# A change to a kernel

A Trainium2 kernel in raw Bass. Each change is traced through the code before it is run; then its result is given, and at the end why.

## The inputs

From the reference program:

~~~python
D_MODEL = 1024
BATCH = 1
SEQ = 256
DEPTH = 1
LRU_HEADS = 8
LRU_WIDTH = D_MODEL // 2
LRU_HEAD_DIM = LRU_WIDTH // LRU_HEADS
LRU_CONV = 4
LRU_C = 8.0
ATTN_HEADS = 8
ATTN_WIDTH = D_MODEL // 2
HEAD_DIM = ATTN_WIDTH // ATTN_HEADS
MIX_WIDTH = LRU_WIDTH + ATTN_WIDTH
IN_WIDTH = 2 * LRU_WIDTH + 3 * ATTN_WIDTH
MOBA_BLOCK = 256
MOBA_TOPK = 3
Q_CHUNK = 32
D_FF = 2816
FFN_CONV = 3
EPS = 1e-6
kernel_name = 'hybrid_rglru_moba_convffn'
_drawn_inputs = setup_inputs
def setup_inputs(seed: int = 0) -> dict:
    key = jax.random.key(seed)
    ks = jax.random.split(key, 24)
    f32 = jnp.float32
    def nrm(k, shape, scale):
        return jax.random.normal(k, shape, f32) * scale
    def gain(k, n):
        return 1.0 + 0.05 * jax.random.normal(k, (DEPTH, n), f32)
    u = jax.random.uniform(ks[11], (DEPTH, LRU_WIDTH), f32, 0.9, 0.999)
    a_base = u ** (1.0 / LRU_C)
    return {
        'x': nrm(ks[0], (BATCH, SEQ, D_MODEL), 1.0),
        'mix_norm_g': gain(ks[1], D_MODEL),
        'w_in': nrm(ks[2], (DEPTH, D_MODEL, IN_WIDTH), D_MODEL ** -0.5),
        'lru_conv_w': nrm(ks[3], (DEPTH, LRU_CONV, LRU_WIDTH), LRU_CONV ** -0.5),
        'lru_conv_b': nrm(ks[4], (DEPTH, LRU_WIDTH), 0.02),
        'lru_w_a': nrm(ks[5], (DEPTH, LRU_HEADS, LRU_HEAD_DIM, LRU_HEAD_DIM), LRU_HEAD_DIM ** -0.5),
        'lru_b_a': nrm(ks[6], (DEPTH, LRU_WIDTH), 0.02),
        'lru_w_i': nrm(ks[7], (DEPTH, LRU_HEADS, LRU_HEAD_DIM, LRU_HEAD_DIM), LRU_HEAD_DIM ** -0.5),
        'lru_b_i': nrm(ks[8], (DEPTH, LRU_WIDTH), 0.02),
        'lru_lambda': jnp.log(a_base) - jnp.log1p(-a_base),
        'q_norm_g': gain(ks[9], HEAD_DIM),
        'k_norm_g': gain(ks[10], HEAD_DIM),
        'lru_out_g': gain(ks[12], LRU_WIDTH),
        'attn_out_g': gain(ks[13], ATTN_WIDTH),
        'w_out': nrm(ks[14], (DEPTH, MIX_WIDTH, D_MODEL), MIX_WIDTH ** -0.5),
        'ffn_norm_g': gain(ks[15], D_MODEL),
        'w_up': nrm(ks[16], (DEPTH, D_MODEL, 2 * D_FF), D_MODEL ** -0.5),
        'ffn_conv_w': nrm(ks[17], (DEPTH, FFN_CONV, 2 * D_FF), FFN_CONV ** -0.5),
        'ffn_conv_b': nrm(ks[18], (DEPTH, 2 * D_FF), 0.02),
        'w_down': nrm(ks[19], (DEPTH, D_FF, D_MODEL), D_FF ** -0.5),
    }
def setup_inputs(seed=0):
    import zlib
    import numpy as np
    out = dict(_drawn_inputs(seed))
    spreads = {}
    factors = {'lru_b_a': 21.553, 'lru_b_i': 8.0, 'ffn_conv_b': 4.836}
    for name, (base, spread) in spreads.items():
        noise = np.random.default_rng([zlib.crc32(name.encode()), seed]).standard_normal(out[name].shape)
        drawn = base * np.exp(spread * noise) if base else spread * noise
        out[name] = jnp.asarray(drawn.astype(out[name].dtype))
    for name, factor in factors.items():
        out[name] = (out[name] * factor).astype(out[name].dtype)
    return out
~~~

## The kernel

This version passes the check below. Parts that the changes do not touch are left out, as marked.

~~~python
from contextlib import ExitStack
import concourse.bass as bass
from concourse import mybir
F32 = mybir.dt.float32
F32R = mybir.dt.float32r
ACT = mybir.ActivationFunctionType
ALU = mybir.AluOpType
AX_X = mybir.AxisListType.X
P = 128
D_MODEL = 1024
SEQ = 256
LRU_WIDTH = 512
LRU_HEADS = 8
LRU_HEAD_DIM = LRU_WIDTH // LRU_HEADS
LRU_CONV = 4
LRU_C = 8.0
ATTN_WIDTH = 512
HEADS = 8
HEAD_DIM = ATTN_WIDTH // HEADS
# ... lines 20 to 22 left out
KC = D_MODEL // P
TT = SEQ // P
LC = LRU_WIDTH // P
STEPS = D_FF // P
# ... lines 27 to 37 stand in the diff
LOOP_UNITS = 3 * LOOP_STEPS
U_LOOP = U_FFN + 5
U_LAST = U_LOOP + LOOPS * LOOP_UNITS
UNITS = U_LAST + 1
DMAS = UNITS // 2
assert (STEPS - 2) % LOOP_STEPS == 0 and LOOP_UNITS % RING == 0 and LOOP_UNITS == 2 * RAW and UNITS % 2 == 0
MIX_G, CONV_W, CONV_B, B_A, B_I, LAMBDA = 0, 8, 24, 28, 32, 36
LRU_G, ATTN_G, FFN_G, Q_G, K_G = 40, 44, 48, 56, 57
FFN_W, FFN_B = 58, 58 + FFN_CONV * 2 * STEPS
N_PAR = FFN_B + 2 * STEPS
def build_layer(nc, x, stream, params, gates, out):
    with ExitStack() as ctx:
        def sb(name, shape, dt=F32):
            return ctx.enter_context(nc.sbuf_tensor(name, shape, dt))
        def sem(name):
            return ctx.enter_context(nc.semaphore(name))
        bank = [ctx.enter_context(nc.psum_tensor(f"bank{b}", [P, 512], F32)) for b in range(8)]
        raw = [sb(f"raw{r}", [P, 2 * UNIT]) for r in range(RAW)]
        w_hi = [sb(f"w_hi{r}", [P, UNIT], F32R) for r in range(RING)]
        w_lo = [sb(f"w_lo{r}", [P, UNIT], F32R) for r in range(RING)]
        x_tok = sb("x_tok", [P, TT, D_MODEL])
        h_hi = sb("h_hi", [P, KC, SEQ], F32R)
        h_lo = sb("h_lo", [P, KC, SEQ], F32R)
        mix_hi = sb("mix_hi", [P, KC, SEQ], F32R)
        mix_lo = sb("mix_lo", [P, KC, SEQ], F32R)
        xc = sb("xc", [P, LC, SEQ])
        gate_r = sb("gate_r", [P, LC, SEQ])
        gate_i = sb("gate_i", [P, LC, SEQ])
        decay = sb("decay", [P, LC, SEQ])
        tanh_a = sb("tanh_a", [P, LC, SEQ])
        ygate = sb("ygate", [P, LC, SEQ])
        qk_tok = sb("qk_tok", [P, 2 * TT, ATTN_WIDTH])
        q_T = sb("q_T", [P, LC, SEQ])
        k_T = sb("k_T", [P, LC, SEQ])
        v_tok = sb("v_tok", [P, TT, ATTN_WIDTH])
        p_T = sb("p_T", [P, HEADS, SCORES])
        act_hi = sb("act_hi", [P, 2, SEQ], F32R)
        act_lo = sb("act_lo", [P, 2, SEQ], F32R)
        neg_dist = sb("neg_dist", [P, SCORES])
        ident = sb("ident", [P, P])
        ones = sb("ones", [P, P])
        diag = sb("diag", [P, TT, P])
# ... lines 80 to 86 stand in the diff
        prod = [gate_i[:, j, :] for j in range(2)]
        y_attn = [q_T[:, :, :].rearrange("p c t -> p (c t)")[:, 0:512],
                  q_T[:, :, :].rearrange("p c t -> p (c t)")[:, 512:1024]]
        w_gate = p_T[:, 4:8, :].rearrange("p h s -> p (h s)")[:, 0:2 * LC * P].rearrange(
# ... lines 91 to 94 left out
        sq_tok = flat(p_T)[:, 2560:3072]
        eps = small[:, 0:1]
        x_ss, x_rms, x_rstd = small[:, 2:4], small[:, 4:6], small[:, 6:8]
        lam_u, lam_z, lam_z2, lam_s, log_c = (small[:, 8 + 4 * j:12 + 4 * j] for j in range(5))
        row_sum = small[:, 28:44].rearrange("p (h m) -> p h m", m=TT)
        neg_max = small[:, 44:60].rearrange("p (h m) -> p h m", m=TT)
        row_rec = small[:, 60:76].rearrange("p (h m) -> p h m", m=TT)
        q_scale = small[:, 76:80]
        y_rms, y_rstd = small[:, 80:82], small[:, 82:84]
# ... lines 104 to 107 left out
        qk_ss, qk_rms, qk_rstd = (small[:, 104 + 32 * j:136 + 32 * j].rearrange("p (g h) -> p g h", h=HEADS)
                                  for j in range(3))
        raw_landed = [sem(f"raw_landed{r}") for r in range(RAW)]
        x_landed = [sem(f"x_landed{m}") for m in range(TT)]
        par_landed, first_landed = sem("par_landed"), sem("first_landed")
        gates_landed = sem("gates_landed")
        out_stored = sem("out_stored")
        hi_done, lo_done, unit_used = sem("hi_done"), sem("lo_done"), sem("unit_used")
        consts = sem("consts")
# ... lines 117 to 123 stand in the diff
        gates_done, gates_read = sem("gates_done"), sem("gates_read")
        lam_exp, log_c_done = sem("lam_exp"), sem("log_c_done")
        decay_done, a2_done, one_m_a2, root_done = sem("decay_done"), sem("a2_done"), sem("one_m_a2"), sem("root_done")
# ... lines 127 to 133 stand in the diff
        scores, shifted, probs_done = sem("scores"), sem("shifted"), sem("probs_done")
        pT, pT_read = sem("pT"), sem("pT_read")
        o_done, attn_out, a_sq, a_rms_done, a_normed = (
            sem("o_done"), sem("attn_out"), sem("a_sq"), sem("a_rms_done"), sem("a_normed"))
        aT, aT_hi = sem("aT"), sem("aT_hi")
        wout_done, x2_done, f_sq, f_rms_done, f_rec, f_normed = (
            sem("wout_done"), sem("x2_done"), sem("f_sq"), sem("f_rms_done"), sem("f_rec"), sem("f_normed"))
        fT, fT_hi, fT_lo = sem("fT"), sem("fT_hi"), sem("fT_lo")
        up_base, conv_g_done, conv_v_done, gelu_done, act_ready = (
            sem("up_base"), sem("conv_g_done"), sem("conv_v_done"), sem("gelu_done"), sem("act_ready"))
        tap_g, tap_v, prod_done, act_hi_done = sem("tap_g"), sem("tap_v"), sem("prod_done"), sem("act_hi_done")
        chain = sem("chain")
        pool_chain = sem("pool_chain")
        down_done, final = sem("down_done"), sem("final")
        def raw_unit(u):
            return raw[(u // 2) % RAW][:, UNIT * (u % 2):UNIT * (u % 2 + 1)]
        def by_chunk(tile):
            return tile[:, :].rearrange("p (kc n) -> p kc n", kc=KC)
        def ffn_units(s):
            if s == 0:
# ... lines 154 to 165 stand in the diff
            return value if it is None else it * per + value
        block = ctx.enter_context(nc.Block())
        @block.sync
        def _(sp):
            x_t = x[0].rearrange("(m p) d -> m p d", p=P)
            for m in range(TT):
                sp.dma_start(x_tok[:, m, :], x_t[m]).then_inc(x_landed[m], 16)
            sp.dma_start(raw[0][:, 0:UNIT], stream[0, :, 0:UNIT]).then_inc(first_landed, 16)
            sp.dma_start(raw[0][:, UNIT:2 * UNIT], stream[0, :, UNIT:2 * UNIT]).then_inc(raw_landed[0], 16)
# ... lines 175 to 219 left out
        def _(act):
# ... lines 221 to 228 left out
            def his(*units):
                for u in units:
                    hi(u)
# ... lines 232 to 235 left out
            for m in range(TT):
# ... lines 237 to 240 left out
                act.activation(x_rms[:, m:m + 1], x_ss[:, m:m + 1], ACT.Sqrt, bias=eps,
                               scale=1.0 / D_MODEL).then_inc(x_rms_done, 1)
            act.wait_ge(x_rec, 1)
            act.activation(x_norm[0], x_tok[:, 0, :], ACT.Copy, scale=x_rstd[:, 0:1]).then_inc(x_normed, 1)
            his(0)
            act.wait_ge(par_landed, 16)
            for kc in range(KC):
# ... lines 248 to 364 stand in the diff
                    act.wait_ge(x2_done, 2 * m + n + 1)
                    if m or n:
                        act.wait_ge(f_sq, 2 * m + n)
                    act.activation(sq_tok, x_tok[:, m, 512 * n:512 * (n + 1)], ACT.Square,
                                   accum_out=f_ss[:, 2 * m + n:2 * m + n + 1]).then_inc(f_sq, 1)
                act.wait_ge(f_added, m + 1)
                act.activation(f_rms[:, m:m + 1], f_sum[:, m:m + 1], ACT.Sqrt, bias=eps,
                               scale=1.0 / D_MODEL).then_inc(f_rms_done, 1)
                act.wait_ge(f_rec, m + 1)
                act.activation(x_norm[m][:, 0:512], x_tok[:, m, 0:512], ACT.Copy,
                               scale=f_rstd[:, m:m + 1]).then_inc(f_normed, 1)
# ... lines 376 to 407 left out
        def _(dve):
            links = [0]
            def link(ins):
                links[0] += 1
# ... lines 412 to 418 stand in the diff
                for u in units:
                    lo(u)
            def make_diag(rms, rstd, m, done):
                link(dve.reciprocal(rstd[:, m:m + 1], rms[:, m:m + 1]))
                dve.tensor_scalar(diag[:, m, :], ident[:, :], rstd[:, m:m + 1], None, ALU.mult).then_inc(done, 1)
# ... lines 424 to 426 left out
            for m in range(TT):
                dve.wait_ge(x_rms_done, m + 1)
                dve.reciprocal(x_rstd[:, m:m + 1], x_rms[:, m:m + 1]).then_inc(x_rec, 1)
            dve.wait_ge(x_rec, TT)
            dve.tensor_scalar(x_norm[1], x_tok[:, 1, :], x_rstd[:, 1:2], None, ALU.mult).then_inc(x_normed, 1)
            los(0)
            for kc in range(KC):
# ... lines 434 to 443 stand in the diff
            link(dve.tensor_tensor(lam_z, lam_u, lam_z2, ALU.mult))
            link(dve.tensor_tensor(lam_z2, lam_z, lam_z, ALU.mult))
            link(dve.tensor_scalar(lam_s, lam_z2, 1.0 / 17, None, ALU.mult))
            for k in range(7, 0, -1):
                link(dve.scalar_tensor_tensor(lam_s, lam_s, 1.0 / (2 * k + 1), lam_z2, ALU.add, ALU.mult))
            link(dve.scalar_tensor_tensor(lam_s, lam_s, 1.0, lam_z, ALU.add, ALU.mult))
# ... lines 450 to 563 stand in the diff
                    half = slice(512 * n, 512 * (n + 1))
                    if m == TT - 1 and n == 1:
# ... lines 566 to 572 stand in the diff
                                  ALU.add).then_inc(f_added, 1)
                dve.wait_ge(f_rms_done, m + 1)
                dve.reciprocal(f_rstd[:, m:m + 1], f_rms[:, m:m + 1]).then_inc(f_rec, 1)
                dve.wait_ge(f_rec, m + 1)
                dve.tensor_scalar(x_norm[m][:, 512:1024], x_tok[:, m, 512:1024], f_rstd[:, m:m + 1], None,
                                  ALU.mult).then_inc(f_normed, 1)
            for kc in range(KC):
                if kc % 2 == 0:
                    dve.wait_ge(fT_hi, kc + 2)
# ... lines 582 to 619 left out
            ffn_taps(STEPS - 1, 1, tap_v, conv_v_done)
            ffn_act(STEPS - 1)
            for m in range(TT):
# ... lines 623 to 629 stand in the diff
            def three(acc, lhs_hi, lhs_lo, rhs_hi, rhs_lo, first, last):
                pe.matmul(acc, lhs_hi, rhs_hi, start=first, stop=False)
                pe.matmul(acc, lhs_hi, rhs_lo, start=False, stop=False)
                return pe.matmul(acc, lhs_lo, rhs_hi, start=False, stop=last)
            def split(u, it=None):
                pe.wait_ge(lo_done, at_pass(it, LOOP_UNITS, u + 1))
            def cols_unit(u, acc, h_ready=None, it=None):
                split(u, it)
                whi, wlo = by_chunk(w_hi[u % RING]), by_chunk(w_lo[u % RING])
                for kc in range(KC):
                    if h_ready is not None:
                        pe.wait_ge(h_ready, kc + 1)
# ... lines 642 to 651 stand in the diff
                                    w_hi[u % RING][:, cols], w_lo[u % RING][:, cols], kc == 0, kc == KC - 1)
                ins.then_inc(unit_used, 1)
            def down_like(u, banks, m, lhs_hi, lhs_lo, first, last):
                tok = slice(P * m, P * (m + 1))
                return [three(banks[2 * m + n][:, :], lhs_hi[:, tok], lhs_lo[:, tok],
                              w_hi[u % RING][:, 512 * n:512 * (n + 1)], w_lo[u % RING][:, 512 * n:512 * (n + 1)],
                              first, last) for n in range(2)]
            pe.wait_ge(consts, 2)
            pe.wait_ge(x_normed, TT)
            for kc in range(KC):
# ... lines 662 to 688 stand in the diff
                if h == 0:
                    pe.wait_ge(qkT_read, LC)
# ... lines 691 to 742 stand in the diff
                for m in range(TT):
                    ins = out_unit(u, m)[-1]
# ... lines 745 to 763 stand in the diff
                pe.wait_ge(f_normed, 2 * m + 2)
                for kc in range(KC):
                    ins = pe.transpose(f_at(kc)[:, P * m:P * (m + 1)], x_norm[m][:, P * kc:P * (kc + 1)], ident[:, :])
                    if m == TT - 1 and kc % 2 == 1:
                        ins.then_inc(fT, 1)
            for m in range(TT):
# ... lines 770 to 777 stand in the diff
                    if m == 0 and j == KC - 1:
                        second.then_inc(wout_done, 1)
                    elif m == 1:
                        second.then_inc(unit_used, 1)
# ... lines 782 to 784 left out
            def ffn_up(s, it=None):
                for which, u in enumerate(ffn_units(s)[0:2]):
                    if s >= 2:
                        pe.wait_ge((conv_g_done, conv_v_done)[which], at_pass(it, LOOP_STEPS, s - 1))
                    cols_unit(u, up_bank(s, which)[:, 0:SEQ], fT_lo if s == 0 and which == 0 else None, it)
            def ffn_down(s, u, it=None):
# ... lines 791 to 797 stand in the diff
                            end.then_inc(down_done, 1)
                if s < STEPS - 1:
                    ends[-1].then_inc(unit_used, 1)
# ... lines 801 to 809 left out
def lay_out(v, np):
    def by_channels(w, col, width, n):
        part = w[:, col:col + width].reshape(KC, P, n, P)
        return part.transpose(2, 1, 0, 3).reshape(n, P, UNIT)
# ... lines 814 to 816 left out
    w_in, w_up = v["w_in"][0], v["w_up"][0]
    gate_units = by_channels(w_up, 0, D_FF, STEPS)
    value_units = by_channels(w_up, D_FF, D_FF, STEPS)
    down_units = by_rows(v["w_down"][0], STEPS)
    ffn = [gate_units[0], value_units[0]]
    for s in range(1, STEPS):
# ... lines 823 to 831 stand in the diff
        np.stack(ffn)])
    stream = units.reshape(DMAS, 2, P, UNIT).transpose(0, 2, 1, 3).reshape(DMAS, P, 2 * UNIT)
    rows = [v["mix_norm_g"], v["lru_conv_w"], v["lru_conv_b"], v["lru_b_a"], v["lru_b_i"], v["lru_lambda"],
# ... lines 835 to 838 left out
    for g, w in enumerate((v["lru_w_a"][0], v["lru_w_i"][0])):
        for h in range(LRU_HEADS):
            at = LRU_HEAD_DIM * (h % 2)
# ... lines 842 to 859 left out
~~~

## The check

Each version is built for the chip and then run in the instruction-level simulator with its race detector on. The run must end, and the outputs must be finite and agree with the reference within bounds. A version can fail by a data race, a semaphore race, a deadlock, NaN or inf, wrong values, a read of memory that it has not written, or a refusal by the build. The simulator fills memory that was never written with NaN and refuses most reads of bytes that still belong to an earlier tile.

## Change 1, to the kernel above

~~~diff
--- before.py
+++ after.py
@@ -27,11 +27,13 @@
 UNIT = 1024
 RAW = 6
 RING = 6
+P_SLOTS = 5
 MASKED = -3.0e38
 KEYS = [P, 2 * P]
 KEY_AT = [0, P]
 SCORES = sum(KEYS)
-U_X, U_Q, U_K, U_Y, U_V, U_O = 0, 4, 8, 12, 16, 20
+U_Q, U_K, U_X, U_Y, U_V, U_O = 0, 4, 8, 12, 16, 20
+VECTOR_HI = range(18, 23)
 U_FFN = 28
 LOOP_STEPS = 4
 LOOPS = (STEPS - 2) // LOOP_STEPS
@@ -80,7 +82,7 @@
         par = sb("par", [P, N_PAR])
         small = sb("small", [P, 200])
         probs = [qk_tok[:, :, :].rearrange("p a b -> p (a b)")[:, SCORES * j:SCORES * (j + 1)]
-                 for j in range(4)]
+                 for j in range(P_SLOTS)]
         conv_g = [xc[:, j, :] for j in range(2)]
         conv_v = [xc[:, 2 + j, :] for j in range(2)]
         gelu_g = [gate_r[:, j, :] for j in range(2)]
@@ -117,7 +119,7 @@
         dist_done = sem("dist_done")
         warm, x_normed = sem("warm"), sem("x_normed")
         x_sq, x_sq_1 = sem("x_sq"), sem("x_sq_1")
-        q_scale_done, f_added = sem("q_scale_done"), sem("f_added")
+        own_hi, q_scale_done, f_added = sem("own_hi"), sem("q_scale_done"), sem("f_added")
         x_rms_done, x_rec = sem("x_rms_done"), sem("x_rec")
         xT, hT_hi, hT_lo = sem("xT"), sem("hT_hi"), sem("hT_lo")
         conv_base, conv_done = sem("conv_base"), sem("conv_done")
@@ -127,7 +129,7 @@
         lru_in, scan_done = sem("lru_in"), sem("scan_done")
         ygate_done, y_done, y_sq = sem("ygate_done"), sem("y_done"), sem("y_sq")
         y_sum, y_rms_done, y_diag, y_bc = sem("y_sum"), sem("y_rms_done"), sem("y_diag"), sem("y_bc")
-        y_scaled, mix_ready = sem("y_scaled"), sem("mix_ready")
+        mix_ready = sem("mix_ready")
         qk_sq, qk_sum, qk_rms_done, qk_norm = sem("qk_sq"), sem("qk_sum"), sem("qk_rms_done"), sem("qk_norm")
         qkT, qkT_read = sem("qkT"), sem("qkT_read")
         v_ready = sem("v_ready")
@@ -154,12 +156,18 @@
                 return [U_FFN, U_FFN + 1]
             return [U_FFN + 3 * s - 1 + k for k in range(3)]
         def up_bank(s, which):
-            return bank[(0, 1, 4, 5)[2 * (s % 2) + which]]
-        DOWN = (2, 3, 6, 7)
-        O_ACC = (0, 1, 4, 5)
-        QK_T = (2, 3, 4, 5)
+            return bank[(0, 1, 6, 7)[2 * (s % 2) + which]]
+        Q_ACC, K_ACC, X_ACC = bank[0:2], bank[2:4], bank[4:8]
+        Y_ACC, V_ACC = bank[2:4], bank[4:6]
+        QK_T = bank[0:4]
+        S_BANK, P_BANK = bank[0:2], bank[6:8]
+        Y_NORM, O_BANK, A_T = bank[3], bank[2:4], bank[4:6]
+        O_ACC = (bank[0], bank[1], bank[6], bank[7])
+        DOWN = (bank[4], bank[5], bank[2], bank[3])
+        def hi_count(u):
+            return u + 1 - sum(v <= u for v in VECTOR_HI)
         def f_at(kc):
-            return bank[DOWN[kc // 2]][:, SEQ * (kc % 2):SEQ * (kc % 2 + 1)]
+            return DOWN[kc // 2][:, SEQ * (kc % 2):SEQ * (kc % 2 + 1)]
         def slope(h):
             return 2.0 ** (-8.0 * (h + 1) / HEADS)
         def at_pass(it, per, value):
@@ -248,117 +256,112 @@
                 act.wait_ge(xT, kc + 1)
                 act.activation(h_hi[:, kc, :], bank[kc][:, 0:SEQ], ACT.Copy,
                                scale=par[:, MIX_G + kc:MIX_G + kc + 1]).then_inc(hT_hi, 1)
+                if kc == 3:
+                    his(1)
+            his(2, 3, 4, 5, 6, 7, 8)
+            def squares(g, acc, last_unit):
+                act.wait_ge(unit_used, last_unit + 1)
+                if g >= 1:
+                    act.wait_ge(qk_sum, g)
+                act.activation(sq_tok, acc[:, :], ACT.Square).then_inc(qk_sq, 1)
+            def roots(g):
+                act.wait_ge(qk_sum, g + TT)
+                act.activation(qk_rms[:, g:g + TT, :], qk_ss[:, g:g + TT, :], ACT.Sqrt, bias=eps,
+                               scale=1.0 / HEAD_DIM).then_inc(qk_rms_done, 1)
+            def conv_first(c):
+                act.wait_ge(unit_used, U_X + c + 1)
+                w3 = CONV_W + (LRU_CONV - 1) * LC + c
+                act.activation(xc[:, c, :], X_ACC[c][:, 0:SEQ], ACT.Identity, bias=par[:, CONV_B + c:CONV_B + c + 1],
+                               scale=par[:, w3:w3 + 1]).then_inc(conv_base, 1)
+            def exps(h):
+                act.wait_ge(shifted, h + 1)
+                for m in range(TT):
+                    part = slice(KEY_AT[m], KEY_AT[m] + KEYS[m])
+                    act.activation(probs[h % P_SLOTS][:, part], probs[h % P_SLOTS][:, part], ACT.Exp, scale=-1.0,
+                                   bias=neg_max[:, h, m:m + 1],
+                                   accum_out=row_sum[:, h, m:m + 1]).then_inc(probs_done, 1)
+            def p_out(h):
+                act.wait_ge(pT, h + 1)
+                act.activation(p_T[:, h, :], P_BANK[h % 2][:, 0:SCORES], ACT.Copy).then_inc(pT_read, 1)
+            squares(0, Q_ACC[0], U_K - 1)
+            squares(1, Q_ACC[1], U_K - 1)
+            roots(0)
+            his(9, 10, 11, 12)
+            squares(2, K_ACC[0], U_X - 1)
+            squares(3, K_ACC[1], U_X - 1)
+            roots(2)
+            his(13, 14)
+            conv_first(0)
+            his(15)
+            conv_first(1)
+            act.wait_ge(q_scale_done, 1)
+            for c in range(LC):
+                act.wait_ge(qkT, c + 1)
+                act.activation(q_T[:, c, :], QK_T[c][:, 0:SEQ], ACT.Copy, scale=q_scale[:, c:c + 1])
+                act.activation(k_T[:, c, :], QK_T[c][:, SEQ:2 * SEQ], ACT.Copy,
+                               scale=par[:, K_G:K_G + 1]).then_inc(qkT_read, 1)
+            his(16)
             act.activation(lam_z, par[:, LAMBDA:LAMBDA + LC], ACT.Abs).then_inc(lam_exp, 1)
-            his(1)
+            conv_first(2)
             act.wait_ge(lam_exp, 1)
             act.activation(lam_u, lam_z, ACT.Exp, scale=-1.0).then_inc(lam_exp, 1)
-            his(2, 3)
-            for c in range(LC):
-                act.wait_ge(unit_used, U_X + c + 1)
-                w3 = CONV_W + (LRU_CONV - 1) * LC + c
-                act.activation(xc[:, c, :], bank[c][:, 0:SEQ], ACT.Identity, bias=par[:, CONV_B + c:CONV_B + c + 1],
-                               scale=par[:, w3:w3 + 1]).then_inc(conv_base, 1)
-                his(U_Q + c)
-            his(8)
-            def squares(m, u, b):
-                act.wait_ge(unit_used, u)
-                if m >= 1:
-                    act.wait_ge(qk_sum, m)
-                act.activation(sq_tok, bank[b][:, :], ACT.Square).then_inc(qk_sq, 1)
-            squares(0, U_K, 4)
-            his(9)
-            squares(1, U_K, 5)
+            exps(0)
+            exps(1)
+            his(17)
+            conv_first(3)
+            exps(2)
+            exps(3)
             for c in range(LC):
                 act.wait_ge(gates_done, c + 1)
-                act.activation(gate_r[:, c, :], bank[c][:, 0:SEQ], ACT.Sigmoid,
+                act.activation(gate_r[:, c, :], X_ACC[c][:, 0:SEQ], ACT.Sigmoid,
                                bias=par[:, B_A + c:B_A + c + 1])
-                act.activation(gate_i[:, c, :], bank[c][:, SEQ:2 * SEQ], ACT.Sigmoid,
+                act.activation(gate_i[:, c, :], X_ACC[c][:, SEQ:2 * SEQ], ACT.Sigmoid,
                                bias=par[:, B_I + c:B_I + c + 1]).then_inc(gates_read, 1)
-                if c == 1:
-                    his(10)
-            his(11)
+            exps(4)
             act.wait_ge(log_c_done, 1)
             act.wait_ge(gates_read, LC)
             for c in range(LC):
                 act.activation(decay[:, c, :], gate_r[:, c, :], ACT.Exp, scale=log_c[:, c:c + 1])
                 act.activation(tanh_a[:, c, :], gate_r[:, c, :], ACT.Tanh,
                                scale=log_c[:, c:c + 1]).then_inc(decay_done, 1)
-            his(12)
             act.wait_ge(decay_done, LC)
             act.activation(flat(gate_r), flat(decay), ACT.Square).then_inc(a2_done, 1)
-            squares(2, U_Y, 6)
-            his(13)
-            squares(3, U_Y, 7)
-            act.wait_ge(qk_sum, 4)
-            act.activation(qk_rms, qk_ss, ACT.Sqrt, bias=eps, scale=1.0 / HEAD_DIM).then_inc(qk_rms_done, 1)
+            p_out(0)
+            p_out(1)
+            exps(5)
+            exps(6)
+            exps(7)
             act.wait_ge(one_m_a2, 1)
             act.activation(flat(tanh_a), flat(tanh_a), ACT.Sqrt, scale=-1.0).then_inc(root_done, 1)
-            his(14, 15)
-            act.wait_ge(q_scale_done, 1)
-            for c in range(LC):
-                act.wait_ge(qkT, c + 1)
-                act.activation(q_T[:, c, :], bank[QK_T[c]][:, 0:SEQ], ACT.Copy, scale=q_scale[:, c:c + 1])
-                act.activation(k_T[:, c, :], bank[QK_T[c]][:, SEQ:2 * SEQ], ACT.Copy,
-                               scale=par[:, K_G:K_G + 1]).then_inc(qkT_read, 1)
-                if c == 1:
-                    his(16)
-            his(17)
+            p_out(2)
+            p_out(3)
             for j in range(2):
                 act.wait_ge(unit_used, U_Y + 2 * j + 2)
-                act.activation(ygate[:, 2 * j:2 * j + 2, :], bank[j][:, :].rearrange("p (c t) -> p c t", c=2),
+                act.activation(ygate[:, 2 * j:2 * j + 2, :], Y_ACC[j][:, :].rearrange("p (c t) -> p c t", c=2),
                                ACT.Gelu_apprx_tanh).then_inc(ygate_done, 1)
-            def exps(h):
-                act.wait_ge(shifted, h + 1)
-                for m in range(TT):
-                    part = slice(KEY_AT[m], KEY_AT[m] + KEYS[m])
-                    act.activation(probs[h % 4][:, part], probs[h % 4][:, part], ACT.Exp, scale=-1.0,
-                                   bias=neg_max[:, h, m:m + 1],
-                                   accum_out=row_sum[:, h, m:m + 1]).then_inc(probs_done, 1)
-            def p_out(h):
-                act.wait_ge(pT, h + 1)
-                act.activation(p_T[:, h, :], bank[2 + h % 2][:, 0:SCORES], ACT.Copy).then_inc(pT_read, 1)
-            exps(0)
-            exps(1)
-            his(18)
+            for h in range(4, HEADS):
+                p_out(h)
             act.wait_ge(y_done, 1)
             act.activation(flat(xc), flat(ygate), ACT.Square).then_inc(y_sq, 1)
-            his(19)
-            p_out(0)
-            p_out(1)
-            exps(2)
-            exps(3)
-            his(20)
-            p_out(2)
-            p_out(3)
-            exps(4)
-            exps(5)
-            his(21)
-            p_out(4)
-            p_out(5)
-            his(22)
-            exps(6)
-            exps(7)
+            his(23, 24)
             act.wait_ge(y_sum, 1)
-            act.activation(y_rms, bank[2][:, 0:TT], ACT.Sqrt, bias=eps, scale=1.0 / LRU_WIDTH).then_inc(y_rms_done, 1)
-            his(23)
-            p_out(6)
-            p_out(7)
+            act.activation(y_rms, Y_NORM[:, 0:TT], ACT.Sqrt, bias=eps, scale=1.0 / LRU_WIDTH).then_inc(y_rms_done, 1)
+            his(25)
             for m in range(TT):
                 act.wait_ge(unit_used, U_O)
-                act.activation(v_tok[:, m, :], bank[6 + m][:, :], ACT.Copy).then_inc(v_ready, 1)
-            his(24)
+                act.activation(v_tok[:, m, :], V_ACC[m][:, :], ACT.Copy).then_inc(v_ready, 1)
+            his(26)
             for m in range(TT):
                 act.wait_ge(attn_out, m + 1)
                 act.activation(sq_tok, y_attn[m], ACT.Square, accum_out=a_ss[:, m:m + 1]).then_inc(a_sq, 1)
                 act.wait_ge(a_sq, m + 1)
                 act.activation(a_rms[:, m:m + 1], a_ss[:, m:m + 1], ACT.Sqrt, bias=eps,
                                scale=1.0 / ATTN_WIDTH).then_inc(a_rms_done, 1)
-            his(25)
+            his(27)
             for c in range(LC):
                 act.wait_ge(aT, c // 2 + 1)
-                act.activation(mix_hi[:, LC + c, :], bank[2 + c // 2][:, SEQ * (c % 2):SEQ * (c % 2 + 1)], ACT.Copy,
+                act.activation(mix_hi[:, LC + c, :], A_T[c // 2][:, SEQ * (c % 2):SEQ * (c % 2 + 1)], ACT.Copy,
                                scale=par[:, ATTN_G + c:ATTN_G + c + 1]).then_inc(aT_hi, 1)
-            his(26, 27)
             for m in range(TT):
                 hi(U_FFN + m)
                 for n in range(2):
@@ -412,7 +415,13 @@
                 ins.then_inc(chain, 1)
                 dve.wait_ge(chain, links[0])
             def lo(u, it=None):
-                dve.wait_ge(hi_done, at_pass(it, LOOP_UNITS, u + 1))
+                if u in VECTOR_HI:
+                    dve.wait_ge(raw_landed[(u // 2) % RAW], 16 * (u // 2 // RAW + 1))
+                    dve.wait_ge(unit_used, u - RING + 1)
+                    dve.tensor_copy(w_hi[u % RING][:, :], raw_unit(u)).then_inc(own_hi, 1)
+                    dve.wait_ge(own_hi, u - VECTOR_HI[0] + 1)
+                else:
+                    dve.wait_ge(hi_done, at_pass(it, LOOP_UNITS, hi_count(u)))
                 dve.tensor_tensor(w_lo[u % RING][:, :], raw_unit(u), w_hi[u % RING][:, :].bitcast(F32),
                                   ALU.subtract).then_inc(lo_done, 1)
             def los(*units):
@@ -434,10 +443,65 @@
                 dve.wait_ge(hT_hi, kc + 1)
                 dve.scalar_tensor_tensor(h_lo[:, kc, :], bank[kc][:, 0:SEQ], par[:, MIX_G + kc:MIX_G + kc + 1],
                                          h_hi[:, kc, :].bitcast(F32), ALU.mult, ALU.subtract).then_inc(hT_lo, 1)
-            los(1)
+                if kc == 3:
+                    los(1)
+            los(2, 3)
             dve.wait_ge(dist_done, TT + HEADS)
             dve.tensor_scalar(q_scale, q_scale, par[:, Q_G:Q_G + 1], None, ALU.mult).then_inc(q_scale_done, 1)
-            los(2)
+            los(4, 5, 6, 7, 8)
+            def head_sums(g):
+                dve.wait_ge(qk_sq, g + 1)
+                dve.tensor_reduce(qk_ss[:, g, :], sq_tok.rearrange("p (h d) -> p h d", h=HEADS), AX_X,
+                                  ALU.add).then_inc(qk_sum, 1)
+            def head_norms(g, acc):
+                dve.wait_ge(qk_rms_done, g // TT + 1)
+                link(dve.reciprocal(qk_rstd[:, g:g + TT, :], qk_rms[:, g:g + TT, :]))
+                for m in range(TT):
+                    dve.tensor_tensor(qk_tok[:, g + m, :].rearrange("p (h d) -> p h d", h=HEADS),
+                                      acc[m][:, :].rearrange("p (h d) -> p h d", h=HEADS),
+                                      qk_rstd[:, g + m, :].unsqueeze(2).to_broadcast([P, HEADS, HEAD_DIM]),
+                                      ALU.mult).then_inc(qk_norm, 1)
+            def conv_rest(c):
+                dve.wait_ge(conv_base, c + 1)
+                for back in range(1, LRU_CONV):
+                    col = CONV_W + (LRU_CONV - 1 - back) * LC + c
+                    tap = dve.scalar_tensor_tensor(xc[:, c, back:SEQ], X_ACC[c][:, 0:SEQ - back],
+                                                   par[:, col:col + 1], xc[:, c, back:SEQ], ALU.mult, ALU.add)
+                    if back < LRU_CONV - 1:
+                        link(tap)
+                tap.then_inc(conv_done, 1)
+            def shift(h):
+                dve.wait_ge(scores, h + 1)
+                if h == 0:
+                    dve.wait_ge(dist_done, TT)
+                if h >= P_SLOTS:
+                    dve.wait_ge(pT, h - P_SLOTS + 1)
+                for m in range(TT):
+                    part = slice(KEY_AT[m], KEY_AT[m] + KEYS[m])
+                    ins = dve.tensor_tensor_reduce(probs[h % P_SLOTS][:, part], S_BANK[h % 2][:, part],
+                                                   neg_dist[:, part], -slope(h), 3.4e38, ALU.add, ALU.min,
+                                                   neg_max[:, h, m:m + 1])
+                ins.then_inc(shifted, 1)
+            head_sums(0)
+            head_sums(1)
+            head_norms(0, Q_ACC)
+            los(9, 10, 11, 12)
+            head_sums(2)
+            head_sums(3)
+            head_norms(2, K_ACC)
+            los(13)
+            conv_rest(0)
+            los(14)
+            conv_rest(1)
+            los(15)
+            shift(0)
+            shift(1)
+            conv_rest(2)
+            los(16)
+            shift(2)
+            shift(3)
+            conv_rest(3)
+            los(17)
             dve.wait_ge(lam_exp, 2)
             link(dve.tensor_scalar(lam_z, lam_u, 2.0, None, ALU.add))
             link(dve.reciprocal(lam_z2, lam_z))
@@ -450,114 +514,63 @@
             link(dve.tensor_scalar(lam_p, par[:, LAMBDA:LAMBDA + LC], -1.0, 0.0, ALU.mult, ALU.max))
             link(dve.scalar_tensor_tensor(lam_p, lam_s, 2.0, lam_p, ALU.mult, ALU.add))
             dve.tensor_scalar(log_c, lam_p, -LRU_C, None, ALU.mult).then_inc(log_c_done, 1)
-            los(3)
-            for c in range(LC):
-                dve.wait_ge(conv_base, c + 1)
-                for back in range(1, LRU_CONV):
-                    col = CONV_W + (LRU_CONV - 1 - back) * LC + c
-                    tap = dve.scalar_tensor_tensor(xc[:, c, back:SEQ], bank[c][:, 0:SEQ - back], par[:, col:col + 1],
-                                                   xc[:, c, back:SEQ], ALU.mult, ALU.add)
-                    if back < LRU_CONV - 1:
-                        link(tap)
-                tap.then_inc(conv_done, 1)
-                los(U_Q + c)
-            def head_sums(g):
-                dve.wait_ge(qk_sq, g + 1)
-                dve.tensor_reduce(qk_ss[:, g, :], sq_tok.rearrange("p (h d) -> p h d", h=HEADS), AX_X,
-                                  ALU.add).then_inc(qk_sum, 1)
-            los(8)
-            head_sums(0)
-            los(9)
-            head_sums(1)
-            los(10)
+            shift(4)
+            los(18)
             dve.wait_ge(gates_read, LC)
             dve.wait_ge(conv_done, LC)
             dve.tensor_tensor(flat(gate_i), flat(gate_i), flat(xc), ALU.mult).then_inc(lru_in, 1)
-            los(11, 12)
+            los(19)
             dve.wait_ge(a2_done, 1)
             dve.scalar_tensor_tensor(flat(tanh_a), flat(gate_r), 1.0, flat(tanh_a), ALU.add,
                                      ALU.mult).then_inc(one_m_a2, 1)
-            head_sums(2)
-            los(13)
-            head_sums(3)
-            dve.wait_ge(qk_rms_done, 1)
-            link(dve.reciprocal(qk_rstd, qk_rms))
-            for g in range(2 * TT):
-                dve.tensor_tensor(qk_tok[:, g, :].rearrange("p (h d) -> p h d", h=HEADS),
-                                  bank[4 + g][:, :].rearrange("p (h d) -> p h d", h=HEADS),
-                                  qk_rstd[:, g, :].unsqueeze(2).to_broadcast([P, HEADS, HEAD_DIM]),
-                                  ALU.mult).then_inc(qk_norm, 1)
-            los(14)
+            shift(5)
+            shift(6)
+            shift(7)
+            los(20)
             dve.wait_ge(root_done, 1)
             dve.wait_ge(lru_in, 1)
             link(dve.tensor_tensor(flat(gate_r), flat(tanh_a), flat(gate_i), ALU.mult))
-            los(15)
             for c in range(LC):
                 dve.tensor_tensor_scan(tanh_a[:, c, :], decay[:, c, :], gate_r[:, c, :], 0.0, ALU.mult,
                                        ALU.add).then_inc(scan_done, 1)
-            los(16, 17)
+            los(21)
             dve.wait_ge(ygate_done, 2)
             dve.wait_ge(scan_done, LC)
             dve.tensor_tensor(flat(ygate), flat(tanh_a), flat(ygate), ALU.mult).then_inc(y_done, 1)
-            def shift(h):
-                dve.wait_ge(scores, h + 1)
-                if h == 0:
-                    dve.wait_ge(dist_done, TT)
-                if h >= 4:
-                    dve.wait_ge(pT, h - 3)
-                for m in range(TT):
-                    part = slice(KEY_AT[m], KEY_AT[m] + KEYS[m])
-                    ins = dve.tensor_tensor_reduce(probs[h % 4][:, part], bank[4 + h % 2][:, part], neg_dist[:, part],
-                                                   -slope(h), 3.4e38, ALU.add, ALU.min, neg_max[:, h, m:m + 1])
-                ins.then_inc(shifted, 1)
-            shift(0)
-            shift(1)
-            los(18)
-            shift(2)
-            shift(3)
-            los(19)
-            shift(4)
-            shift(5)
-            los(20)
-            shift(6)
-            shift(7)
-            los(21)
+            los(22, 23, 24)
             dve.wait_ge(consts, 2)
             dve.wait_ge(y_rms_done, 1)
             for m in range(TT):
                 make_diag(y_rms, y_rstd, m, y_diag)
-            los(22)
+            los(25)
             dve.wait_ge(y_bc, 1)
             for c in range(LC):
-                dve.scalar_tensor_tensor(decay[:, c, :], ygate[:, c, :], par[:, LRU_G + c:LRU_G + c + 1],
-                                         bank[2][:, SEQ:2 * SEQ], ALU.mult, ALU.mult).then_inc(y_scaled, 1)
-            dve.wait_ge(y_scaled, LC)
-            link(dve.tensor_copy(mix_hi[:, 0:LC, :], decay[:, :, :]))
-            dve.tensor_tensor(mix_lo[:, 0:LC, :], decay[:, :, :], mix_hi[:, 0:LC, :].bitcast(F32),
-                              ALU.subtract).then_inc(mix_ready, 1)
-            los(23)
+                link(dve.scalar_tensor_tensor(decay[:, c, :], ygate[:, c, :], par[:, LRU_G + c:LRU_G + c + 1],
+                                              Y_NORM[:, SEQ:2 * SEQ], ALU.mult, ALU.mult))
+                link(dve.tensor_copy(mix_hi[:, c, :], decay[:, c, :]))
+                dve.tensor_tensor(mix_lo[:, c, :], decay[:, c, :], mix_hi[:, c, :].bitcast(F32),
+                                  ALU.subtract).then_inc(mix_ready, 1)
             dve.wait_ge(probs_done, HEADS * TT)
             link(dve.reciprocal(row_rec, row_sum))
-            los(24)
+            los(26)
             dve.wait_ge(o_done, 1)
             for m in range(TT):
                 dve.tensor_tensor(y_attn[m].rearrange("p (h d) -> p h d", h=HEADS),
-                                  bank[6 + m][:, :].rearrange("p (h d) -> p h d", h=HEADS),
+                                  O_BANK[m][:, :].rearrange("p (h d) -> p h d", h=HEADS),
                                   row_rec[:, :, m:m + 1].to_broadcast([P, HEADS, HEAD_DIM]),
                                   ALU.mult).then_inc(attn_out, 1)
             for m in range(TT):
                 dve.wait_ge(a_rms_done, m + 1)
                 link(dve.reciprocal(a_rstd[:, m:m + 1], a_rms[:, m:m + 1]))
                 dve.tensor_scalar(y_attn[m], y_attn[m], a_rstd[:, m:m + 1], None, ALU.mult).then_inc(a_normed, 1)
-            los(25)
+            los(27)
             for j in range(2):
                 dve.wait_ge(aT_hi, 2 * j + 2)
                 for c in (2 * j, 2 * j + 1):
-                    dve.scalar_tensor_tensor(mix_lo[:, LC + c, :], bank[2 + j][:, SEQ * (c % 2):SEQ * (c % 2 + 1)],
+                    dve.scalar_tensor_tensor(mix_lo[:, LC + c, :], A_T[j][:, SEQ * (c % 2):SEQ * (c % 2 + 1)],
                                              par[:, ATTN_G + c:ATTN_G + c + 1],
                                              mix_hi[:, LC + c, :].bitcast(F32),
                                              ALU.mult, ALU.subtract).then_inc(mix_ready, 1)
-            los(26, 27)
             for m in range(TT):
                 lo(U_FFN + m)
                 for n in range(2):
@@ -566,7 +579,7 @@
                         dve.wait_ge(unit_used, U_FFN)
                     else:
                         dve.wait_ge(wout_done, 2 * m + n + 1)
-                    dve.tensor_tensor(x_tok[:, m, half], x_tok[:, m, half], bank[O_ACC[2 * m + n]][:, :],
+                    dve.tensor_tensor(x_tok[:, m, half], x_tok[:, m, half], O_ACC[2 * m + n][:, :],
                                       ALU.add).then_inc(x2_done, 1)
                 dve.wait_ge(f_sq, 2 * m + 2)
                 dve.tensor_tensor(f_sum[:, m:m + 1], f_ss[:, 2 * m:2 * m + 1], f_ss[:, 2 * m + 1:2 * m + 2],
@@ -623,7 +636,7 @@
                 for n in range(2):
                     half = slice(512 * n, 512 * (n + 1))
                     dve.wait_ge(down_done, 2 * m + n + 1)
-                    dve.tensor_tensor(x_tok[:, m, half], x_tok[:, m, half], bank[DOWN[2 * m + n]][:, :],
+                    dve.tensor_tensor(x_tok[:, m, half], x_tok[:, m, half], DOWN[2 * m + n][:, :],
                                       ALU.add).then_inc(final, 1)
         @block.tensor
         def _(pe):
@@ -642,10 +655,12 @@
                     ins = three(acc, whi[:, kc, :], wlo[:, kc, :], h_hi[:, kc, :], h_lo[:, kc, :],
                                 kc == 0, kc == KC - 1)
                 ins.then_inc(unit_used, 1)
-            def rows_unit(u, first_unit, banks):
+            def rows_unit(u, first_unit, banks, h_ready=None):
                 split(u)
                 for k in range(2):
                     kc, cols = 2 * (u - first_unit) + k, slice(512 * k, 512 * (k + 1))
+                    if h_ready is not None:
+                        pe.wait_ge(h_ready, kc + 1)
                     for m in range(TT):
                         tok = slice(P * m, P * (m + 1))
                         ins = three(banks[m][:, :], h_hi[:, kc, tok], h_lo[:, kc, tok],
@@ -662,27 +677,9 @@
                 for m in range(TT):
                     ins = pe.transpose(bank[kc][:, P * m:P * (m + 1)], x_norm[m][:, P * kc:P * (kc + 1)], ident[:, :])
                 ins.then_inc(xT, 1)
-            for c in range(LC):
-                cols_unit(U_X + c, bank[c][:, 0:SEQ], hT_lo)
-            for j in range(4):
-                rows_unit(U_Q + j, U_Q, bank[4:6])
-            pe.wait_ge(gates_landed, 16)
-            for c in range(LC):
-                pe.wait_ge(conv_done, c + 1)
-                pe.matmul(bank[c][:, 0:SEQ], w_gate[:, 0, c, :], xc[:, c, :], start=True, stop=True)
-                pe.matmul(bank[c][:, SEQ:2 * SEQ], w_gate[:, 1, c, :], xc[:, c, :], start=True,
-                          stop=True).then_inc(gates_done, 1)
-            for j in range(4):
-                rows_unit(U_K + j, U_K, bank[6:8])
-            pe.wait_ge(gates_read, LC)
-            for c in range(LC):
-                cols_unit(U_Y + c, bank[c // 2][:, SEQ * (c % 2):SEQ * (c % 2 + 1)])
             def transpose_qk(c):
-                if c == 0:
-                    pe.wait_ge(qk_norm, 2 * TT)
                 for g in range(2 * TT):
-                    ins = pe.transpose(bank[QK_T[c]][:, P * g:P * (g + 1)], qk_tok[:, g, P * c:P * (c + 1)],
-                                       ident[:, :])
+                    ins = pe.transpose(QK_T[c][:, P * g:P * (g + 1)], qk_tok[:, g, P * c:P * (c + 1)], ident[:, :])
                 ins.then_inc(qkT, 1)
             def score(h):
                 c, rows_h = h // 2, slice(HEAD_DIM * (h % 2), HEAD_DIM * (h % 2 + 1))
@@ -691,52 +688,82 @@
                 if h >= 2:
                     pe.wait_ge(shifted, h - 1)
                 for m in range(TT):
-                    ins = pe.matmul(bank[4 + h % 2][:, KEY_AT[m]:KEY_AT[m] + KEYS[m]],
+                    ins = pe.matmul(S_BANK[h % 2][:, KEY_AT[m]:KEY_AT[m] + KEYS[m]],
                                     q_T[rows_h, c, P * m:P * (m + 1)], k_T[rows_h, c, 0:KEYS[m]],
                                     start=True, stop=True)
                 ins.then_inc(scores, 1)
             def transpose_p(h):
                 pe.wait_ge(probs_done, TT * (h + 1))
+                if h == 0:
+                    pe.wait_ge(gates_read, LC)
                 if h >= 2:
                     pe.wait_ge(pT_read, h - 1)
-                if h == 6:
-                    pe.wait_ge(y_scaled, LC)
                 for b in range(SCORES // P):
-                    ins = pe.transpose(bank[2 + h % 2][:, P * b:P * (b + 1)], probs[h % 4][:, P * b:P * (b + 1)],
+                    ins = pe.transpose(P_BANK[h % 2][:, P * b:P * (b + 1)], probs[h % P_SLOTS][:, P * b:P * (b + 1)],
                                        ident[:, :])
                 ins.then_inc(pT, 1)
+            def gates_product(c):
+                pe.wait_ge(conv_done, c + 1)
+                pe.matmul(X_ACC[c][:, 0:SEQ], w_gate[:, 0, c, :], xc[:, c, :], start=True, stop=True)
+                pe.matmul(X_ACC[c][:, SEQ:2 * SEQ], w_gate[:, 1, c, :], xc[:, c, :], start=True,
+                          stop=True).then_inc(gates_done, 1)
+            def y_unit(c):
+                cols_unit(U_Y + c, Y_ACC[c // 2][:, SEQ * (c % 2):SEQ * (c % 2 + 1)])
+            for j in range(4):
+                rows_unit(U_Q + j, U_Q, Q_ACC, hT_lo)
+            for j in range(4):
+                rows_unit(U_K + j, U_K, K_ACC)
+            cols_unit(U_X, X_ACC[0][:, 0:SEQ])
+            cols_unit(U_X + 1, X_ACC[1][:, 0:SEQ])
+            pe.wait_ge(qk_norm, 2 * TT)
             for c in range(LC):
                 transpose_qk(c)
-            for h in range(2):
-                score(h)
-            for j in range(4):
-                rows_unit(U_V + j, U_V, bank[6:8])
-                if j < 3:
-                    score(2 * j + 2)
-                    score(2 * j + 3)
-                    transpose_p(2 * j)
-                    transpose_p(2 * j + 1)
+            cols_unit(U_X + 2, X_ACC[2][:, 0:SEQ])
+            score(0)
+            score(1)
+            cols_unit(U_X + 3, X_ACC[3][:, 0:SEQ])
+            score(2)
+            score(3)
+            y_unit(0)
+            pe.wait_ge(gates_landed, 16)
+            for c in range(LC):
+                gates_product(c)
+            score(4)
+            y_unit(1)
+            transpose_p(0)
+            transpose_p(1)
+            score(5)
+            y_unit(2)
+            transpose_p(2)
+            transpose_p(3)
+            score(6)
+            score(7)
+            y_unit(3)
+            transpose_p(4)
+            transpose_p(5)
+            rows_unit(U_V, U_V, V_ACC)
+            transpose_p(6)
+            transpose_p(7)
+            rows_unit(U_V + 1, U_V, V_ACC)
+            rows_unit(U_V + 2, U_V, V_ACC)
             pe.wait_ge(y_sq, 1)
-            pe.wait_ge(pT_read, 5)
             for m in range(TT):
                 for c in range(LC):
-                    ins = pe.matmul(bank[2][:, m:m + 1], xc[:, c, P * m:P * (m + 1)], ones[:, 0:1],
+                    ins = pe.matmul(Y_NORM[:, m:m + 1], xc[:, c, P * m:P * (m + 1)], ones[:, 0:1],
                                     start=(c == 0), stop=(c == LC - 1))
             ins.then_inc(y_sum, 1)
+            rows_unit(U_V + 3, U_V, V_ACC)
             pe.wait_ge(y_diag, TT)
             for m in range(TT):
-                ins = pe.matmul(bank[2][:, SEQ + P * m:SEQ + P * (m + 1)], ones[:, :], diag[:, m, :],
+                ins = pe.matmul(Y_NORM[:, SEQ + P * m:SEQ + P * (m + 1)], ones[:, :], diag[:, m, :],
                                 start=True, stop=True)
             ins.then_inc(y_bc, 1)
-            transpose_p(6)
-            transpose_p(7)
             def out_unit(u, m):
                 kc = u - U_O
-                return down_like(u, [bank[b] for b in O_ACC], m, mix_hi[:, kc, :], mix_lo[:, kc, :],
-                                 kc == 0, kc == KC - 1)
-            pe.wait_ge(ygate_done, 2)
+                pe.wait_ge(mix_ready, kc + 1)
+                return down_like(u, O_ACC, m, mix_hi[:, kc, :], mix_lo[:, kc, :], kc == 0, kc == KC - 1)
             pe.wait_ge(shifted, HEADS)
-            pe.wait_ge(mix_ready, 1)
+            pe.wait_ge(pT_read, HEADS)
             for j in range(LC):
                 u = U_O + j
                 split(u)
@@ -745,19 +772,19 @@
                 ins.then_inc(unit_used, 1)
                 if j == 0:
                     pe.wait_ge(v_ready, TT)
-                    pe.wait_ge(pT_read, HEADS)
+                    pe.wait_ge(mix_ready, LC)
                     for h in range(HEADS):
                         dst = slice(HEAD_DIM * h, HEAD_DIM * (h + 1))
-                        pe.matmul(bank[6][:, dst], p_T[:, h, 0:P], v_tok[:, 0, dst], start=True, stop=True)
-                        pe.matmul(bank[7][:, dst], p_T[:, h, P:2 * P], v_tok[:, 0, dst], start=True, stop=False)
-                        ins = pe.matmul(bank[7][:, dst], p_T[:, h, 2 * P:3 * P], v_tok[:, 1, dst],
+                        pe.matmul(O_BANK[0][:, dst], p_T[:, h, 0:P], v_tok[:, 0, dst], start=True, stop=True)
+                        pe.matmul(O_BANK[1][:, dst], p_T[:, h, P:2 * P], v_tok[:, 0, dst], start=True, stop=False)
+                        ins = pe.matmul(O_BANK[1][:, dst], p_T[:, h, 2 * P:3 * P], v_tok[:, 1, dst],
                                         start=False, stop=True)
                     ins.then_inc(o_done, 1)
             pe.wait_ge(a_normed, TT)
             for c in range(LC):
                 for m in range(TT):
                     at = SEQ * (c % 2) + P * m
-                    ins = pe.transpose(bank[2 + c // 2][:, at:at + P], y_attn[m][:, P * c:P * (c + 1)], ident[:, :])
+                    ins = pe.transpose(A_T[c // 2][:, at:at + P], y_attn[m][:, P * c:P * (c + 1)], ident[:, :])
                 if c % 2 == 1:
                     ins.then_inc(aT, 1)
             def transpose_f(m):
@@ -770,8 +797,6 @@
                 for j in range(LC, KC):
                     u = U_O + j
                     split(u)
-                    if m == 0:
-                        pe.wait_ge(mix_ready, 1 + j - LC + 1)
                     first, second = out_unit(u, m)
                     if j == KC - 1:
                         first.then_inc(wout_done, 1)
@@ -791,7 +816,7 @@
                 split(u, it)
                 pe.wait_ge(act_ready, at_pass(it, LOOP_STEPS, s + 1))
                 for m in range(TT):
-                    ends = down_like(u, [bank[b] for b in DOWN], m, act_hi[:, s % 2, :], act_lo[:, s % 2, :],
+                    ends = down_like(u, DOWN, m, act_hi[:, s % 2, :], act_lo[:, s % 2, :],
                                      s == 0, s == STEPS - 1)
                     if s == STEPS - 1:
                         for end in ends:
@@ -823,9 +848,9 @@
         ffn += [gate_units[s], value_units[s], down_units[s - 1]]
     ffn.append(down_units[STEPS - 1])
     units = np.concatenate([
-        by_channels(w_in, 0, LRU_WIDTH, LC),
         by_rows(w_in[:, 1024:1536], 4),
         by_rows(w_in[:, 1536:2048], 4),
+        by_channels(w_in, 0, LRU_WIDTH, LC),
         by_channels(w_in, LRU_WIDTH, LRU_WIDTH, LC),
         by_rows(w_in[:, 2048:2560], 4),
         by_rows(v["w_out"][0], KC),
~~~

### Trace

1. Hunks in order.
 - Constants: `P_SLOTS = 5`; unit order becomes Q 0-3, K 4-7, X 8-11, Y 12-15, V 16-19, O 20-27; `VECTOR_HI = range(18, 23)`.
 - `probs` gets five slices of `qk_tok`.
 - Semaphores: `own_hi` is added and `y_scaled` removed.
 - Bank names: Q 0-1, K 2-3, X 4-7, Y 2-3, V 4-5, QK_T 0-3, S 0-1, P 6-7, Y_NORM 3, O_BANK 2-3, A_T 4-5, O_ACC 0,1,6,7, DOWN 4,5,2,3, up 0,1,6,7.
 - Scalar and Vector streams are reordered; `lo` splits units 18-22 itself.
 - Tensor stream is reordered; `mix_ready` is counted per chunk.
 - `lay_out` puts Q and K before X.

2. Space of `probs`. `qk_tok` holds 4 x 512 = 2048 floats per partition; five slots of 384 end at 1920. Slot 4 fits. `shift(0)` overwrites qk_tok after `scores`, which follows all `transpose_qk` and `qkT_read` = 4. That closes the reuse.

3. Unit layout. Q and K rows, then channels of X, Y, then V, O: this matches the concatenate order. `rows_unit(U_Q + j, U_Q, ...)` uses kc = 2j+k, 0..7. Fine.

4. Does `hi_done` still count correctly? Scalar hi order printed: 0, then 1 in the kc loop, 2-8, 9-12, 13, 14, 15, 16, 17, 23, 24, 25, 26, 27, U_FFN, U_FFN + 1. `hi_count(17)` = 18, `hi_count(23)` = 24-5 = 19, the nineteenth increment. `hi_count(28)` = 24. In the loop, `at_pass` adds it*12 to the passed value; both are consistent. The body of `hi` is left out; it presumably waits `raw_landed` and `unit_used`, neither affected by hi count. The feeding stream in `sp` must not reuse a raw slot before its units are split: its wait is in the left-out lines. If it waits on `lo_done`, `lo` order is still by unit, which covers units the Vector engine split.

5. `lo` for 18: slot (9)%6 = 3, wait 16*(9//6+1) = 32. Raw slot 3 carries DMA 3 and 9: right. Unit 22: DMA 11, slot 5, 32. Slot 0's first half is on `first_landed`, but DMA 6 there is not used by units 18-22. `unit_used` wait for 18 is 13, meaning units 0..12 used, and slot 18%6 = 0 was last used by unit 12. Does the read of the old w_hi by `lo` of 12 precede? Same engine, and unit 12 used by Tensor needs lo_done 13. `own_hi` counts 1..5. `tensor_copy` into an F32R tile is legal as before (`mix_hi` copy used it).
 `hi(23)` on Scalar writes slot 5, last used by 17; unaffected.

6. `unit_used` order on Tensor must be increasing in u. Stream: Q 0-3, K 4-7, X 8, 9, 10, 11, `y_unit(0)` 12, 13, 14, 15, V 16, 17, 18, 19, O 20-23, then 24-27 through m == 1. Good.

7. Bank hazards at the start. The xT transposes fill banks 0-7 columns 0:256. Q writes banks 0-1 whole; the first rows unit waits only `hT_lo` >= 1 for kc 0. Bank 1 is written by m = 1 at kc = 0, while bank 1 holds the transpose of kc 1, read by Scalar (`hT_hi` 2) and Vector (`hT_lo` 2). Question: can matmul kc=0, m=1 overwrite bank 1 before chunk 1 is read? The code: in `rows_unit`, `pe.wait_ge(h_ready, kc + 1)` with kc = 0 waits 1. Then m = 0 writes `Q_ACC[0]` = bank 0, safe, and m = 1 writes `Q_ACC[1]` = bank 1. `split(0)` waits `lo_done` >= 1. On Vector, `los(0)` precedes the kc loop, so lo_done 1 comes before hT_lo 1. Nothing printed between guarantees `hT_lo` >= 2. Vector's increment for kc = 1 requires `hT_hi` 2, after Scalar reads bank 1. After `hT_lo` = 1 Tensor issues three matmuls to bank 0 and then three into bank 1. Vector's read of bank 1 for kc = 1 is concurrent with them: nothing orders it.

8. Test this against the old code: `cols_unit(U_X + c, bank[c]..., hT_lo)` for c = 0 wrote bank 0 alone, waiting on every chunk 1..8 before moving to bank 1. So the old wait did cover it; the new does not. The matmul at kc = 0, m = 1 has `start` true and writes all 512 columns of bank 1, so columns 0:256 of transposed chunk 1 are replaced. Could another wait hold Tensor? Before the Q units it printed only `consts`, `x_normed` and, per kc, the transposes; the line between `for kc in range(KC):` and the inner loop is not a left-out range beyond the hunk's context, and it concerns xT in any case, ahead of the reads. `gates_landed` was moved later. No.

9. Is the overlap real in time? After `hT_lo` = 1, Vector's next instruction waits `hT_hi` 2 and reads bank 1. The three fp32r matmuls into bank 0 have 512 columns each, several hundred ns; the Vector instruction over 256 PSUM columns is of the same order. Either way there is no semaphore edge, and the Trainium skill's PSUM page says a Tensor write and a Vector or Scalar read of one bank and quadrant must be semaphore-guarded. A happens-before race detector sees the unordered pair of accesses on bank 1.

10. Remaining places, briefly. K writes banks 2-3 after all `hT_lo` = 8 in unit 3: ordered. X in banks 4-7 likewise. `transpose_qk` in banks 0-3 follows `qk_norm` 4, whose Vector reads follow the Scalar squares. `S_BANK` waits `qkT_read` 4 at h = 0. `y_unit(0)` writes bank 2 after that. Gates overwrite X_ACC after `conv_done`; `conv_rest` read it last. `transpose_p(0)` waits `gates_read`. V in banks 4-5 is after that too. Y_NORM bank 3 is written after `y_sq`, which follows `y_done` and `ygate_done`.

11. `w_gate` lies in `p_T[:, 4:8]`, floats 1536 to 2560, and `sq_tok` is 2560:3072. `p_out(4)` waits `pT` 5, after the gates products on Tensor. `p_out(6)` and `p_out(7)` write 2304:3072, after the head sums. O_BANK 2-3 is written after `mix_ready` 4, whose last Vector read of `Y_NORM` precedes. Bank 2 `ygate_done` precedes too. O_ACC 0,1 waits `shifted` 8 and 6,7 waits `pT_read` 8. A_T 4-5 follows `v_ready`. `up_bank` 0,1 for step 0 falls after the x2 adds via left-out lines and f_at banks 4,5,2,3.

12. Slot reuse of `probs`: `shift(5)` waits `pT` 1, and Tensor's `transpose_p(0)` precedes `score(5)`; it needs `probs_done` 2 and `gates_read`, both earlier on Scalar. `lo(18)` needs `unit_used` 13, unit 12, issued before `score(4)`: no cycle. `lo(19)` needs 14, `y_unit(1)`, which needs `lo` 13: fine. `lo(20)` needs 15 and `lo(21)` needs 16, `y_unit(3)` after `score(7)`, which waits `shifted` 6; Vector issued `shift(5)` to `shift(7)` before `los(20)`. `lo(22)` needs 17, unit 16. No deadlock seen.

13. Weighing. The other reuse is covered by named waits. The bank 1 overwrite in step 7 stands: the write of `Q_ACC[1]` at kc = 0 is held by `hT_lo` 1 only, while chunk 1 is read out of `bank[1]` for `h_hi` and `h_lo`. It is met near the start of the kernel, before any value could reach an output. Wrong values might follow too, but the unordered accesses would be reported first. The forecast is a data race on PSUM bank 1.

Verdict before the run: it fails with a data race (chance of passing: 6 in 100).

### Result

The version failed with a data race.

~~~text
PsumBankConflict: PSUM bank conflict (core 0): PE WRITE(bank1) and the earlier Activation READ(bank1) both use PSUM bank 1, partitions 0-31, and nothing orders them: the earlier instruction is Activation instruction #8 and engine PE is only synchronized with Activation instructions through #7.
Prior Instruction I-203 : ACT Activation wait:S[xT]>=2 out=[dt.float32r@h_hi_set+256:[[2048, 128], [1, 256]]] in=[dt.float32@bank1_set:[[512, 128], [1, 256]], 0, dt.float32@par_set+1:[[234, 128], [1, 1]], 0] func=ActivationFunctionType.Copy  update:S[hT_hi]++1
Current Instruction I-1299 :  PE Matmult out=[dt.float32@bank1_set:[[512, 128], [1, 512]]] in=[dt.float32r@w_hi0_set:[[1024, 128], [1, 512]], dt.float32r@h_hi_set+128:[[2048, 128], [1, 128]]] start_tensor_calc=True stop_tensor_calc=False tile_size=(128, 128) tile_position=(0, 0) 
~~~

## Trying a fix

Step 7 found it. I-203 is the Scalar copy of chunk 1 (`xT` 2, `h_hi` offset 256, `bank1`); I-1299 is `Q_ACC[1]`'s `start` matmul, still on chunk 0 by its `h_hi` offset 128. Tensor needs `hT_lo` at `TT` before either Q bank's first write.

~~~diff
--- before.py
+++ after.py
@@ -661,5 +661,5 @@
                     kc, cols = 2 * (u - first_unit) + k, slice(512 * k, 512 * (k + 1))
                     if h_ready is not None:
-                        pe.wait_ge(h_ready, kc + 1)
+                        pe.wait_ge(h_ready, max(kc + 1, TT))
                     for m in range(TT):
                         tok = slice(P * m, P * (m + 1))
~~~

Vector raises `hT_lo` to 2 only after its own read of bank 1, which waited for `hT_hi` 2, so both reads precede the matmul. K and X banks already follow `hT_lo` 8. The count needs nothing from the Q units: chunk 1 depends on `xT`, and unit 1 is split only after chunk 3, so no cycle arises. A later race hidden by this one, or a raw-slot wait in the left-out lines, remains the risk. Chance of passing: 84 in 100.

The patched version passed the check.

The run confirms that waiting for `TT` orders both chunk 1 reads before `Q_ACC[1]`'s first write: a cure, not run on a chip. "before either Q bank's first write" is too strong: bank 0 needs only `hT_lo` 1. The patch therefore gives up the overlap of bank 0's first three matmuls with chunk 1's reads; waiting for 2 just before the m = 1 matmuls at kc = 0 would avoid that, though that version was not run. The raw-slot risk concerned left-out lines.

## Why change 1 failed

A PSUM bank may be overwritten only after its last reader, whichever operand chunk the matmul consumes. In the passing kernel X ran first, through `cols_unit(U_X + c, bank[c][:, 0:SEQ], hT_lo)`: bank 0 alone was written until the wait had reached 8.

The Trainium skill's PSUM page says the hardware does not arbitrate: an overlap can raise an error and give wrong data. Even without one, chunk 1 could be overwritten unread.

The trace in hindsight. The forecast was right. Step 7 decided it, and step 8 found what had protected the earlier order. Step 8 also speaks of a line between `for kc in range(KC):` and the inner loop; by the hunk's line numbers the two are adjacent, so there is no such line, and no wait can stand there. Step 7 singled out "Vector's read of bank 1" as unordered; the message names Scalar's read, which is unordered for the same reason and which step 13 includes. The other waits in steps 7 and 8 recount correctly: `lo_done`, `consts` and `x_normed` do not cover chunk 1. Step 9's durations are an estimate that the verdict does not need. Steps 4 and 11 lean on left-out lines (`hi`, the `sp` waits, the up-projection's ordering). The patched version, which differs only in the wait, settles under this check the doubts of steps 4 to 6 and 10 to 12.

To carry over. When a change makes a different unit the first writer of PSUM banks that still hold staged chunks, check for each bank it writes that the semaphore count covers that bank's last reader, and not only the operand chunk being consumed.
